# A change to a kernel

A Trainium2 kernel in raw Bass. Each change is traced through the code before it is run; then its result is given, and at the end why.

## The inputs

From the reference program:

~~~python
D_MODEL = 1024
BATCH = 1
SEQ = 256
DEPTH = 2
HEAD_DIM = 64
BRANCH_WIDTH = D_MODEL
N_BRANCH = 3
SSM_INNER = BRANCH_WIDTH
SSM_HEAD_DIM = 64
SSM_HEADS = SSM_INNER // SSM_HEAD_DIM
SSM_GROUPS = 4
SSM_HEADS_PER_GROUP = SSM_HEADS // SSM_GROUPS
SSM_STATE = 128
SSM_CONV_DIM = SSM_INNER + 2 * SSM_GROUPS * SSM_STATE
CONV_WIDTH = 4
SSD_CHUNK = 128
SWA_HEADS = BRANCH_WIDTH // HEAD_DIM
SWA_KV_HEADS = 4
SWA_GROUP = SWA_HEADS // SWA_KV_HEADS
SWA_WINDOW = 128
SWA_BLOCK = 128
FOX_HEADS = BRANCH_WIDTH // HEAD_DIM
FOX_BLOCK = 128
ROPE_THETA = 10000.0
NORM_EPS = 1e-6
IN_SIZES = (SSM_CONV_DIM, SSM_INNER, SSM_HEADS,
            SWA_HEADS * HEAD_DIM, SWA_KV_HEADS * HEAD_DIM, SWA_KV_HEADS * HEAD_DIM, BRANCH_WIDTH,
            FOX_HEADS * HEAD_DIM, FOX_HEADS * HEAD_DIM, FOX_HEADS * HEAD_DIM, FOX_HEADS, BRANCH_WIDTH,
            N_BRANCH * D_MODEL)
N_IN = sum(IN_SIZES)
DEPTH_2 = 1
MEM_LEN = 256
SSM_WIDTH = 512
SSM_GROUP = 16
SSM_STATE_2 = 64
def setup_inputs(seed=0):
    out = dict(first_inputs(seed))
    for name, value in second_inputs(seed + 1).items():
        if name != "x":
            out[name + "_2"] = value
    return out
def setup_inputs(seed=0):
    import zlib
    import numpy as np
    out = dict(_drawn_inputs(seed))
    spreads = {}
    factors = {'sinks': 3.731,
     'g_mem_2': 8.0,
     'lam_re_2': 64.0,
     'log_dt_2': 173.504,
     'c_im_2': 28.816,
     'g_q_2': 26.126,
     'g_k_2': 35.378,
     'g_qm_2': 6.594,
     'g_km_2': 7.961,
     'b_group_2': 52.976,
     'b_expert_2': 36.951,
     'lam_im_2': 8.0,
     'b_re_2': 8.0,
     'b_im_2': 8.0,
     'c_re_2': 8.0,
     'w_glu_2': 4.385,
     'g_ffn_2': 6.909}
    for name, (base, spread) in spreads.items():
        noise = np.random.default_rng([zlib.crc32(name.encode()), seed]).standard_normal(out[name].shape)
        drawn = base * np.exp(spread * noise) if base else spread * noise
        out[name] = __import__('jax').numpy.asarray(drawn.astype(out[name].dtype))
    for name, factor in factors.items():
        out[name] = (out[name] * factor).astype(out[name].dtype)
    return out
~~~

## The kernel

This version passes the check below. Parts that the changes do not touch are left out, as marked.

~~~python
from contextlib import ExitStack
from dataclasses import dataclass
import itertools
import numpy as np
import concourse.bass as bass
from concourse import mybir
F32 = mybir.dt.float32
F32R = mybir.dt.float32r
BF16 = mybir.dt.bfloat16
I32 = mybir.dt.int32
ALU = mybir.AluOpType
ACT = mybir.ActivationFunctionType
AX = mybir.AxisListType.X
ADD, SUB, MUL, MAX, MIN = ALU.add, ALU.subtract, ALU.mult, ALU.max, ALU.min
P = 128
D = 1024
S = 256
T = S // P
# ... lines 19 to 27 left out
CH = 512
# ... lines 29 to 39 left out
N_IN2 = GATES2 + 3 * D
SG, SH, SN = 32, 16, 64
ST = SG * SN // P
# ... lines 43 to 50 stand in the diff
SLOT_QUARTERS = SLOTS // 256
LAST_START = [SLOTS - (P // 2 if paired else P) for paired in PAIRED]
UNITS_OF = 12
N_UNITS = UNITS_OF * BLOCKS
RING, LOOK = 8, 6
# ... lines 56 to 82 left out
def braid(main, **sides):
    for side, pieces in BRAID:
        next(sides[side])
        for _ in range(pieces):
# ... lines 87 to 100 left out
class Own:
# ... lines 102 to 104 left out
    def did(self, inst, sem=None, value=None):
        sem = self.sem if sem is None else sem
        if value is None:
            value = self.n.get(sem.name, 0) + 1
        self.n[sem.name] = value
        inst.then_inc(sem, 1)
        self.last = (sem, value)
# ... lines 112 to 152 left out
def build(nc, d, out):
    ctx = ExitStack()
    with ctx:
# ... lines 156 to 159 left out
        def over_tile(name, cols, tile, skip=0, dt=F32R):
            return nc.alloc_sbuf_tensor_at(name, [P, cols], dt, offset=starts[tile] + 4 * skip)
# ... lines 162 to 164 left out
        in_ident, in_consts, in_cols, in_rows, in_mem, in_pos = (sem("in_" + n) for n in ("ident", "consts", "cols", "rows", "mem", "pos"))
# ... lines 166 to 173 left out
        full = [sem(f"full{i}") for i in range(8)]
# ... lines 175 to 188 left out
        in_moe = [sem(f"in_moe{i}") for i in range(6)]
# ... lines 190 to 195 left out
        consts = sb("consts", 1280)
# ... lines 197 to 201 left out
        R = [sb(f"r{i}", T * D) for i in range(11)]
        w_raw = sb("w_raw", 6 * PK * CH)
        w_halves = [(sb(f"w_hi{i}", PK * CH, F32R), sb(f"w_lo{i}", PK * CH, F32R)) for i in range(4)]
        bias_rows = [sb(f"bias{i}", CH) for i in range(2)]
# ... lines 206 to 208 left out
        scratch = [sb(f"scratch{i}", CH) for i in range(4)]
# ... lines 210 to 213 left out
        selmask = sb("selected_mask", T * S, BF16)
        bank_all = ctx.enter_context(nc.psum_tensor("bank", [P, 8 * CH], F32))
        banks = [bank_all[:, i * CH:(i + 1) * CH] for i in range(8)]
        ident, upto, ones_gt = consts[:, 0:128], consts[:, 128:256], consts[:, 256:512]
        ones, above = consts[:, 256:384], consts[:, 384:512]
# ... lines 219 to 274 left out
        def split(tag, src, pair, n_k, ready=None, heads=None, col0=None, whole=False):
            scaled_splits[0] += col0 is not None and not whole
            return Split(tag, src, pair, n_k, ready, heads, col0, scaled_splits[0], whole)
        def cols_of(tag, w, c0, n, dst3, dcol, kind="plain", scale=None, lhs=hT, whole=False):
            got = []
            for o in range(0, n, CH):
                m = min(CH, n - o)
                got.append(Chunk((tag, o // CH), lhs, w[:, c0 + o:c0 + o + m], KD, m, kind,
                                 dst=lambda t, o=o, m=m: dst3[:, t, dcol + o:dcol + o + m], scale=scale, whole=whole))
            return got
        def mix_of(tag, y3, n_k, wg, wp, bias, first, lhs=None, **ready):
            whole = n_k < KD
            yk = lhs if lhs is not None else (y_all[:, 0:n_k, :],) if whole else tuple(a[:, 0:n_k, :] for a in yT)
            hk = (h_all,) if whole else hT
            sp = None if y3 is None else split(tag, y3, yk, n_k, whole=whole, **ready)
            got = []
            for i, n0 in enumerate(range(0, D, CH)):
                got.append(Chunk((tag, "gate", i), hk, wg[:, n0:n0 + CH], KD, CH, "gate", bias=None if bias is None else bias[:, n0:n0 + CH],
                                 split=sp if i == 0 else None, whole=whole))
                got.append(Chunk((tag, "branch", i), yk, wp[:, n0:n0 + CH], n_k, CH, "branch", first=first, needs=sp,
                                 dst=lambda t, n0=n0: m3[:, t, n0:n0 + CH], whole=whole))
            return got
        def out_of(tag, w, ready, whole=False, scale=None):
# ... lines 298 to 329 left out
        for l in range(LAYERS):
# ... lines 331 to 334 left out
            thin = Chunk(("narrow", l), hT, d["w_narrow"][l], KD, NARROW, "turned", dst=scratch[0][0:NARROW, 0:S], pk=KD)
# ... lines 336 to 348 left out
            L.append(e)
# ... lines 350 to 368 left out
        def gate_place(tag):
            if tag == "dsa":
                return lambda n, t: scratch[2 * n + t][:, :]
            tile = R[{"mem": 7, "ssm": 5}[tag]]
            return lambda n, t: tile[:, (2 * n + t) * CH:(2 * n + t + 1) * CH]
        def mix2(i, tag, y3, wup, lhs=None, first=False, **ready):
            yk, place = (y_all[:, 0:4, :],) if lhs is None else lhs, gate_place(tag)
            sp = None if y3 is None else split((tag, 2), y3, yk, 4, whole=True, **ready)
# ... lines 377 to 389 left out
        pieces = []
        def add_pieces(c):
            if c.pk == KD:
                pieces.append((c.src.rearrange("p (k n) -> p k n", k=KD), c.n, KD))
                return
            for k0 in range(0, c.n_k, PK):
                pieces.append((c.src[k0 * P:(k0 + PK) * P, :].rearrange("(k p) n -> p k n", p=P), c.n, PK))
# ... lines 397 to 402 left out
        n_halved = len(pieces)
# ... lines 404 to 406 left out
        def first_unit(x):
            return 0 if x == 0 else UNITS_OF * x - 4
        def units_in(x):
            return 8 if x == 0 else UNITS_OF if x < BLOCKS else 4
        def step_of(u):
            return (0, u) if u < 8 else (1 + (u - 8) // UNITS_OF, (u - 8) % UNITS_OF)
        def whole_unit(u):
            x, i = step_of(u)
            return PAIRED[x - 1] and x > 0 and (i >= 8 or x == BLOCKS)
        halved_units = [u for u in range(N_UNITS) if not whole_unit(u)]
        halved_before = list(itertools.accumulate((not whole_unit(u) for u in range(N_UNITS)), initial=0))
# ... lines 418 to 421 left out
            return hi[:, c:c + D], lo[:, c:c + D]
        def halves_due(u):
# ... lines 424 to 433 stand in the diff
        windows = [tuple(by_k(over_tile(f"window_{n}{i}", KD * P, *window_at[n, i])[:, :], KD) for n in ("hi", "lo")) for i in range(2)]
        def stationary(x):
# ... lines 436 to 447 left out
        slots = over_tile("slots", T * SLOTS, "scratch0")[:, :].rearrange("p (t s) -> p t s", t=T)
        router = by_k(R[1][:, 0:KD * (NGRP + EXP)], KD)
# ... lines 450 to 457 stand in the diff
        position = bias_rows[1][:, 240:244]
# ... lines 459 to 465 stand in the diff
        start_i = bias_rows[1][:, 384:384 + BLOCKS].bitcast(I32)
        row_i = bias_rows[1][:, 424:424 + BLOCKS].bitcast(I32)
        unit_row, lane, index_row = consts[:, 1088:1216], consts[:, 1267:1268], consts[:, 1218:1250]
        counting, stacked = consts[:, CH:2 * CH], consts[:, CH:CH + P // 2]
# ... lines 470 to 472 left out
        def halves(n):
            hi, lo = w_halves[n % 4]
            _, cols, k = pieces[n]
            return tuple(a[:, 0:k * cols].rearrange("p (k n) -> p k n", k=k) for a in (hi, lo))
        def raw_of(n):
            c = (n % 6) * PK * CH
            _, cols, k = pieces[n]
            return w_raw[:, c:c + k * cols].rearrange("p (k n) -> p k n", k=k)
        acc, used_at, last_pv = {}, {}, {}
# ... lines 482 to 491 left out
        def tensor_program(e):
# ... lines 493 to 506 left out
            def transposes(key, blocks, width=4, first=0):
                for g, b0 in enumerate(range(0, len(blocks), width), first):
# ... lines 509 to 511 left out
                    done.then_inc(full[b], 1)
            def blocks_of(y3, n_k):
                return [y3[:, t, k * P:(k + 1) * P] for t in range(T) for k in range(n_k)]
            def do_split(s):
                if s.ready is not None and not s.by_columns:
                    e.wait_ge(*s.ready)
                w = width_of(s)
                for g, _, k in groups_of(s):
                    t = g % T if s.by_columns else g * w // s.n_k
                    if s.heads is not None:
# ... lines 522 to 527 left out
            def await_split(s, group=None):
                if group is not None:
                    await_drained(("split", s.tag, group))
                elif s.col0 is None or s.whole:
# ... lines 532 to 549 left out
            def used(n, inst):
                inst.then_inc(w_used, 1)
                n_used[0] += 1
                used_at[n] = (w_used, n_used[0])
            def dense(chunks):
                for c in chunks:
                    if c.split is not None:
                        do_split(c.split)
                    by_columns = c.needs is not None and c.needs.by_columns
                    if c.needs is not None:
                        await_split(c.needs, 1 if by_columns else None)
                    if c.out == "turned":
# ... lines 562 to 565 left out
                        done.then_inc(full[b], 1)
                        used_at[n] = (full[b], acc[(c.name, 0)][1])
                        yield
                        continue
                    if c.whole:
                        mine = []
                        for i in range(T * c.n_k // PK):
# ... lines 573 to 575 left out
                            if t == 0:
                                mine.append(whole_piece())
# ... lines 578 to 583 left out
                            if k0 + PK == c.n_k:
                                done.then_inc(full[b], 1)
                                used_at[n] = (full[b], acc[(c.name, t)][1])
                            elif t == T - 1:
# ... lines 588 to 592 left out
                    if c.bias is not None:
                        slot = n_bias[0] % 2
                        n_bias[0] += 1
                        e.wait_ge(in_bias[slot], 16 * ((n_bias[0] + 1) // 2))
                        for t, (b, bank) in enumerate(got):
                            done = e.matmul(bank[:, 0:c.n], inverse[:, t * P:(t + 1) * P], bias_halves[slot][:, 0:c.n], start=True, stop=False)
                        done.then_inc(bias_used, 1)
                    for k0 in range(0, c.n_k, c.pk):
                        if c.halved is not None and k0 in (0, 4):
# ... lines 602 to 606 left out
                        for t, (b, bank) in enumerate(got):
                            for k in range(PK):
                                kk = k0 + k
                                done = product(bank[:, 0:c.n], tuple(a[:, kk, t * P:(t + 1) * P] for a in c.lhs), (hi[:, k, :], lo[:, k, :]),
                                               kk == 0 and c.bias is None, kk == c.n_k - 1)
                            if ends:
                                done.then_inc(full[b], 1)
                        if ends:
                            used_at[n] = (full[got[1][0]], acc[(c.name, 1)][1])
# ... lines 616 to 618 left out
            def attention(tag, units, heads, dv, keys_of, products, rest, v_of, p_buf, pT_buf):
                per_bank = min(CH // dv, heads)
                filled = {}
                for i in range(len(units) + 2):
                    if i < len(units):
# ... lines 624 to 629 left out
                        for j in range(2):
                            last[j].then_inc(full[got[j][0]], 1)
                    if 1 <= i <= len(units):
# ... lines 633 to 640 left out
                        done.then_inc(full[b], 1)
                    if i >= 2:
# ... lines 643 to 646 left out
                        for j in range(2):
# ... lines 648 to 659 left out
                            if filled[g] == per_bank:
                                done.then_inc(full[b], 1)
                    yield
            def mamba(l):
                for half in range(2):
                    await_drained((((f"xbc{half}", l), 1), 1))
                    transposes(("raw", l, half), blocks_of(xbc[half], KD))
                    if half == 0:
# ... lines 668 to 671 left out
                        done.then_inc(full[b], 1)
# ... lines 673 to 682 left out
                e.matmul(bank[:, 16:32], upto, adt[:, 1, :], start=True, stop=True).then_inc(full[b], 1)
# ... lines 684 to 686 left out
                for g in range(0, GROUPS, 2):
# ... lines 688 to 690 left out
                    done.then_inc(full[b], 1)
                yield
                for t in range(T):
# ... lines 694 to 696 left out
                    done.then_inc(full[b], 1)
                yield
                todo = [(t, g) for t in range(T) for g in range(GROUPS)]
                for n in range(len(todo) + 1):
                    if n < len(todo):
# ... lines 702 to 706 left out
                        done.then_inc(full[b], 1)
                    if n >= 1:
# ... lines 709 to 718 left out
                        done.then_inc(full[b], 1)
# ... lines 720 to 742 left out
            def forget(l):
# ... lines 744 to 751 left out
                done.then_inc(full[b], 1)
# ... lines 753 to 799 left out
            def sparse():
# ... lines 801 to 805 left out
                for t in range(T):
                    for par in range(2):
# ... lines 808 to 811 left out
                        done.then_inc(full[b], 1)
# ... lines 813 to 817 left out
                def masks(h, t, dst):
                    return e.matmul(dst, idbf[:, :], selmask[:, t * S:(t + 1) * S], start=False, stop=True)
# ... lines 820 to 832 left out
            def ssm():
# ... lines 834 to 836 left out
                def inputs(u):
                    k, j2 = divmod(u, 2)
                    e.wait_ge(in_b[k % 2], 32 * (k // 2 + 1))
                    for w in range(2):
# ... lines 841 to 843 left out
                        done.then_inc(full[b], 1)
                def outputs(k):
# ... lines 846 to 852 left out
                    done.then_inc(full[b], 1)
# ... lines 854 to 866 left out
                for k in range(0, 4, 2):
# ... lines 868 to 871 left out
                    done.then_inc(full[b], 1)
# ... lines 873 to 877 left out
            def route_quarter(q):
# ... lines 879 to 885 left out
                if q == 3:
                    done.then_inc(full[b], 1)
# ... lines 888 to 898 left out
            def moe():
                gate_up, down, turned, chosen_banks, misc = Banks([0, 1]), Banks([2, 3]), Banks([4]), Banks([5, 6]), Banks([7])
                route_quarter(2)
                turn_quarter(3)
                route_quarter(3)
# ... lines 904 to 916 stand in the diff
                def select(q, f, ring=chosen_banks):
                    i, half = divmod(f, 2)
# ... lines 919 to 923 left out
                    done.then_inc(full[b], 1)
                def turn_hidden(x):
# ... lines 926 to 938 left out
                    done.then_inc(full[b], 1)
# ... lines 940 to 946 left out
                for x in range(BLOCKS + 1):
                    for i in range(units_in(x)):
                        u = first_unit(x) + i
# ... lines 950 to 959 left out
                        if i == units_in(x) - 4 and x:
                            await_drained(("hid", x - 1))
# ... lines 962 to 968 stand in the diff
                        else:
                            e.wait_ge(m_lo, halved_before[u] + 1)
# ... lines 971 to 980 left out
                            else:
                                k = i % 4
                                for n, (b, bank) in enumerate(got):
                                    done = product(bank[:, :], tuple(a[:, k * P:(k + 1) * P] for a in hid_t[(x - 1) % 2]),
# ... lines 985 to 991 stand in the diff
            for l in range(LAYERS):
                weave(dense(L[l]["first"]), first(l), n_pieces(L[l]["first"]), FIRST, 0)
# ... lines 994 to 1012 left out
        def vector_program(v):
# ... lines 1014 to 1016 left out
            def await_full(key):
                b, n = acc[key]
                v.wait_ge(full[b], n)
# ... lines 1020 to 1025 left out
            def ts(out_, a, s1, s2, op0, op1=None, sem=None, value=None):
                o.did(v.tensor_scalar(out_, a, s1, s2, op0) if op1 is None else v.tensor_scalar(out_, a, s1, s2, op0, op1), sem, value)
            def stt(out_, a, s1, b, op0, op1, sem=None, value=None):
                o.did(v.scalar_tensor_tensor(out_, a, s1, b, op0, op1), sem, value)
            def rsqrt(r, x, scale, tmp, by=None):
                var, guess = (var_made, rs_guess) if by is None else by
                ts(x, x, scale, EPS, MUL, ADD, var)
                v.wait_ge(guess, nx(guess))
                for _ in range(1 if by is None else 2):
# ... lines 1035 to 1053 left out
            def split_half(s, half):
                for j in range(T):
# ... lines 1056 to 1059 left out
                    tt(by_k(scratch[2 + j][:, :], 4), by_k(bank[:, :], 4), bc(small_cols[:, s.col0 + 4 * half:s.col0 + 4 * half + 4], P), MUL, drained[b], n)
                for j in range(T):
                    hi, lo = (a[:, 4 * half:4 * half + 4, j * P:(j + 1) * P] for a in s.pair)
                    v.wait_ge(half_made, nx(half_made))
                    tt(lo, by_k(scratch[2 + j][:, :], 4), hi.bitcast(F32), SUB, split_made)
# ... lines 1065 to 1076 left out
            def do_split(s):
                groups = list(groups_of(s))
                w = width_of(s)
                if s.whole:
                    for g, (dst,), k in groups if s.col0 is not None else ():
# ... lines 1082 to 1084 left out
                if s.col0 is None:
# ... lines 1086 to 1090 left out
                for g in range(len(groups) + 1):
                    if g < len(groups):
# ... lines 1093 to 1096 left out
                        tt(by_k(scratch[2 + g % 2][:, 0:w * P], w), by_k(bank[:, 0:w * P], w), bc(small_cols[:, s.col0 + k:s.col0 + k + w], P), MUL, drained[b], n)
                    if g:
                        hi, lo = groups[g - 1][1]
                        v.wait_ge(half_made, nx(half_made))
                        tt(lo, by_k(scratch[2 + (g - 1) % 2][:, 0:w * P], w), hi.bitcast(F32), SUB, split_made)
            def evict(c, tiles):
                for t in tiles if c.out != "turned" else ():
                    if c.out == "silu":
                        e_t = scratch[n_silu[0] % 2]
# ... lines 1106 to 1109 left out
                    elif c.out == "branch" and c.whole:
# ... lines 1111 to 1119 left out
                    elif c.out == "branch":
                        await_drained(((c.name[0], "gate", c.name[2]), t))
                        b, n, bank = await_full((c.name, t))
                        if c.first:
                            stt(c.dst(t), scratch[2 + t][:, :], 1.0, bank[:, :], ADD, MUL, drained[b], n)
                        else:
                            stt(scratch[2 + t][:, :], scratch[2 + t][:, :], 1.0, bank[:, :], ADD, MUL, drained[b], n)
                            o.prev()
                            tt(c.dst(t), c.dst(t), scratch[2 + t][:, :], ADD, merged_ready)
                    elif c.out == "residual":
# ... lines 1130 to 1135 left out
            def feed(upto):
                while n_fed[0] <= min(upto, n_halved - 1):
# ... lines 1138 to 1173 left out
            def mamba(l):
# ... lines 1175 to 1177 left out
                offset = small_cols[:, col["conv_b"]:col["conv_b"] + 16]
# ... lines 1179 to 1459 left out
            def sparse():
# ... lines 1461 to 1497 left out
                for t in range(T):
# ... lines 1499 to 1529 left out
                    ts(selmask[:, t * S:(t + 1) * S], isc, -1.0, -NEG, ADD, MUL, sel_ready)
# ... lines 1531 to 1627 left out
            def first_of_highest(x, m, top, hot, key):
                order = consts[:, 1056:1056 + m].unsqueeze(1).to_broadcast([P, T, m])
# ... lines 1630 to 1639 left out
            def low_half(n):
                v.wait_ge(m_hi, n + 1)
                hi, lo = unit_halves(n)
                tt(lo, unit_raw(halved_units[n]), hi.bitcast(F32), SUB, m_lo)
# ... lines 1644 to 1647 left out
                tt(gained[:, t, cols], x3[:, t, cols], gain_row[:, cols], MUL, gained_made)
            def bridge():
                yield
# ... lines 1651 to 1656 stand in the diff
                gain_quarter(1)
                yield
                gain_quarter(2)
                yield
            def route():
# ... lines 1662 to 1689 left out
                over_groups(second, h2)
                tt(hot1, hot1, hot2, ADD)
                o.prev()
                over_groups(chosen, h1)
# ... lines 1694 to 1700 stand in the diff
                stt(key, total, 64.0, key, MUL, ADD)
                stt(key_col, total_col, 64.0, lane[0:EXP, :], MUL, ADD)
# ... lines 1703 to 1711 left out
                for i, col in enumerate((lane[0:EXP, :], count_col)):
                    ts(order_cols[:, EXP + i * BLOCKS:EXP + (i + 1) * BLOCKS], block_rank[0:EXP, :], rank_col, col, ALU.is_equal, MUL, order_in)
# ... lines 1714 to 1720 stand in the diff
                o.prev()
                tt(tok(place), tok(bank[:, 0:T * EXP]), offset.unsqueeze(1).to_broadcast([P, T, EXP]), ADD, drained[b], n)
                tt(count_all, by_rank[:, EXP + BLOCKS:EXP + 2 * BLOCKS], block_skip, SUB)
                tt(offset_all, by_rank[:, EXP + 2 * BLOCKS:EXP + 3 * BLOCKS], block_skip, ADD, drained[bo], no)
                o.prev()
                tt(placed, both, place.unsqueeze(1).to_broadcast([P, 2, T * EXP]), MUL)
# ... lines 1727 to 1739 left out
            def starts():
                tt(start_f, offset_all, block_last, MIN)
                o.prev()
                o.did(v.tensor_copy(start_i, start_f), starts_ready)
                tt(before, offset_all, start_f, SUB)
                o.prev()
                tt(beyond, before, count_all, ADD)
# ... lines 1747 to 1754 left out
            def low_quarter(q):
                half, t = QUARTERS[q]
                dst, src = quarter_of(q)
                v.wait_ge(ht_hi_made, q + 1)
                stt(dst[1], src, row_r[:, t:t + 1], dst[0].bitcast(F32), MUL, SUB, ht_lo_made)
# ... lines 1760 to 1778 left out
            def move_window(x):
# ... lines 1780 to 1783 left out
                start = v.value_load(start_i[0:1, x:x + 1], min_val=0, max_val=LAST_START[x])
                if x >= 2:
                    v.wait_ge(m_used, first_unit(x - 2) + 8)
                v.tensor_copy(window_parts(x)[1], xs[1][:, :, bass.DynSlice(start, SLOTS - LAST_START[x])]).then_inc(window_lo, 1)
            def moe():
# ... lines 1789 to 1815 stand in the diff
                            v.wait_ge(drained[bg], ng)
                            bu, nu = acc[("up", y)]
                            v.wait_ge(m_used, first_unit(y) + 8)
# ... lines 1819 to 1822 left out
                        if x and i == (3 if x < BLOCKS else 0):
                            b, n, bank = await_full(("hid", x - 1))
                            v.wait_ge(hid_hi_made, x)
                            hi, lo = hid_t[(x - 1) % 2]
                            if PAIRED[x - 1]:
# ... lines 1828 to 1837 stand in the diff
                            move_window(x + 1)
                        if (x, i) == (1, 5):
# ... lines 1840 to 1850 left out
            def first(l):
# ... lines 1852 to 1858 left out
                if l == 0:
                    v.wait_ge(in_ident, 16)
                    v.wait_ge(in_consts, 16)
                    o.did(v.tensor_copy(maskbf[:, 0:3 * P], consts[:, 512:896]))
                    o.did(v.tensor_copy(picks[:, :], consts[:, 1250:1267]))
# ... lines 1864 to 1897 left out
        def scalar_program(a):
# ... lines 1899 to 1902 left out
            def await_full(key):
                b, n = acc[key]
                a.wait_ge(full[b], n)
# ... lines 1906 to 1909 left out
            def feed(upto):
                while n_fed[0] <= min(upto, n_halved - 1):
# ... lines 1912 to 1914 left out
                    if n >= 4:
                        a.wait_ge(*used_at[n - 4])
# ... lines 1917 to 1932 left out
            def split_half(s, half):
                for j in range(T):
                    await_drained(("split", s.tag, 2 * half + j))
                    a.copy(s.pair[0][:, 4 * half:4 * half + 4, j * P:(j + 1) * P], by_k(scratch[2 + j][:, :], 4)).then_inc(half_made, 1)
            def do_split(s):
                w = width_of(s)
                if s.whole:
                    for g, (dst,), k in groups_of(s) if s.col0 is None else ():
                        b, bank = await_full(("split", s.tag, g))
                        if s.scale is None:
# ... lines 1943 to 1946 left out
                for g, (hi, lo), k in groups_of(s):
                    if s.col0 is None:
                        b, bank = await_full(("split", s.tag, g))
                        a.copy(hi, by_k(bank[:, 0:w * P], w)).then_inc(half_made, 1)
                    else:
                        await_drained(("split", s.tag, g))
                        a.copy(hi, by_k(scratch[2 + g % 2][:, 0:w * P], w)).then_inc(half_made, 1)
            def evict(c, tiles):
# ... lines 1955 to 1960 left out
                for t in tiles:
                    if c.out == "plain":
# ... lines 1963 to 1965 left out
                        else:
                            by = row_r if c.scale is None else row_q
                            a.mul(c.dst(t), bank[:, 0:c.n], by[:, t:t + 1]).then_inc(drained[b], 1)
                    elif c.out == "silu":
# ... lines 1970 to 1972 left out
                        a.activation(scratch[len(silus) % 2][:, 0:c.n], bank[:, 0:c.n], ACT.Tanh, scale=row_h[:, t:t + 1]).then_inc(tanh_made, 1)
                        silus.append((c.name, t))
                    elif c.out == "gate" and c.whole:
                        b, bank = await_full((c.name, t))
                        a.activation(c.dst(t), bank[:, :], ACT.Tanh, scale=0.5).then_inc(drained[b], 1)
                    elif c.out == "gate":
                        if gate_free[t] is not None:
                            a.wait_ge(*gate_free[t])
                        if t == 0 and c.split is not None and c.split.col0 is not None and not c.split.whole:
                            a.wait_ge(split_made, 4 * c.split.order)
                        b, bank = await_full((c.name, t))
                        a.activation(scratch[2 + t][:, :], bank[:, :], ACT.Tanh, scale=row_h[:, t:t + 1]).then_inc(drained[b], 1)
# ... lines 1985 to 2170 left out
            def move_window(x):
# ... lines 2172 to 2175 left out
                start = a.value_load(start_i[0:1, x:x + 1], min_val=0, max_val=LAST_START[x])
                if x >= 2:
                    a.wait_ge(m_used, first_unit(x - 2) + 8)
# ... lines 2179 to 2185 stand in the diff
                    await_full(("router",))
                a.copy(unit_halves(n)[0], unit_raw(u)).then_inc(m_hi, 1)
# ... lines 2188 to 2210 left out
            def moe():
                square_quarter(3).then_inc(squares_summed, 1)
                a.wait_ge(token_factor, 1)
# ... lines 2214 to 2221 stand in the diff
                    for i in range(units_in(x)):
                        u = first_unit(x) + i
# ... lines 2224 to 2237 left out
                        for n in halves_due(u):
                            high_half(n)
# ... lines 2240 to 2246 stand in the diff
                            move_window(x + 1)
                        if x < BLOCKS and i == 5:
                            b, n = acc[("gate", x)]
                            a.wait_ge(m_used, first_unit(x) + 4)
# ... lines 2251 to 2309 left out
        def pool_program(g):
# ... lines 2311 to 2324 left out
            def gate_biases(upto):
                every = [c for l in range(LAYERS) for c in L[l]["forget"] + L[l]["last"] if c.bias is not None]
                for c in every[n_bias[0]:upto]:
# ... lines 2328 to 2332 left out
            def scale_quarter(k):
                c0, c1 = quarter_mats(k)[2:4]
                tmc = [r[:, :].rearrange("p (i c) -> p i c", i=4) for r in bias_rows]
# ... lines 2336 to 2348 left out
            def braided():
                g.wait_ge(bias_used, sum(c.bias is not None for e in L for c in e["forget"] + e["last"]))
# ... lines 2351 to 2377 left out
            for l in range(LAYERS):
                per = len([c for c in L[l]["forget"] + L[l]["last"] if c.bias is not None])
# ... lines 2380 to 2389 left out
        def sync_program(s):
            n_piece, n_fed = [0], [0]
            def feed(upto):
                while n_fed[0] <= min(upto, len(pieces) - 1):
                    n = n_fed[0]
                    n_fed[0] += 1
                    if n >= 6 + n_halved:
                        s.wait_ge(*used_at[n - 6])
                    elif n >= 6:
                        s.wait_ge(w_lo, n - 5)
                    s.dma_start(raw_of(n), pieces[n][0]).then_inc(in_raw[n % 6], 16)
# ... lines 2401 to 2429 left out
            def ssm():
                yield
                for u in range(8):
                    if u in (1, 3):
                        for w in range(2):
                            b, n = acc[("bu", u // 2, 1, w)]
                            s.wait_ge(full[b], n)
                        load_b(u // 2 + 2)
                    if u in (3, 5):
                        b, n = acc[("ys", (u - 3) // 2)]
                        s.wait_ge(full[b], n)
# ... lines 2441 to 2451 left out
            s.dma_start(ident, d["consts"][:, 0:P]).then_inc(in_ident, 16)
# ... lines 2453 to 2456 left out
            s.dma_start(consts[:, P:1280], d["consts"][:, P:1280]).then_inc(in_consts, 16)
# ... lines 2458 to 2471 left out
            s.wait_ge(full[b], n)
# ... lines 2473 to 2475 left out
                load_b(k)
                load_c(k)
# ... lines 2478 to 2495 stand in the diff
                wr = R[1][:, 0:KD * n_r].rearrange("p (k n) -> p k n", k=KD)
                s.dma_start(wr[:, :, 0:NGRP], d["w_group"].rearrange("(k p) n -> p k n", p=P)).then_inc(in_router, 16)
# ... lines 2498 to 2500 left out
                s.dma_start(counting, d["consts"][:, 1280:1280 + CH]).then_inc(in_counting, 16)
                s.dma_start(bias_rows[0][:, 0:3 * BLOCKS], d["consts"][:, 1280 + CH:1280 + CH + 3 * BLOCKS]).then_inc(in_blocks, 16)
                b, n = acc[("split", ("mem", 2), 1)]
                s.wait_ge(full[b], n)
# ... lines 2505 to 2517 stand in the diff
            s.wait_ge(stored, 16 * T)
def shape_constants():
# ... lines 2520 to 2543 left out
    c[:, 1280 + CH:] = BLOCK_RANK + BLOCK_SKIP + LAST_START
    return c
def kernel(**inputs):
# ... lines 2547 to 2552 left out
    def add(v):
        c0 = sum(x.shape[1] for x in cols)
        cols.append(v.reshape(-1, P).T)
        return c0
    for l in range(LAYERS):
# ... lines 2558 to 2560 left out
        at.append(e)
    e = {n: add(a[n + "_2"][0]) for n in ("g_mem", "g_mix", "g_ffn", "lam_re", "lam_im", "d_skip")}
    e["log_dt"] = add(np.repeat(a["log_dt_2"][0], SN))
    at.append(e)
    rows, rat = [], []
    def addr(v):
        r0 = sum(len(x) for x in rows)
        rows.append(v.reshape(-1))
        return r0
    for l in range(LAYERS):
        rat.append(addr(a["dt_bias"][l]))
# ... lines 2572 to 2576 left out
    rat.append(e)
# ... lines 2578 to 2587 left out
    arrays = {"x": a["x"][0], "w_in": a["w_in"], "w_proj": a["w_proj"], "w_out": a["w_out"],
              "consts": shape_constants(), "cols": np.concatenate(cols, 1), "rows": np.concatenate(rows)[None, :],
# ... lines 2590 to 2596 left out
    for n in ("w_mem_kv", "w_glu", "w_up_ssm", "w_up_dsa", "w_up_mem", "w_group", "w_expert", "w_gate", "w_up", "w_down"):
        arrays[n] = a[n + "_2"][0]
    feed, d = {}, {}
    for n, v in arrays.items():
        v = np.ascontiguousarray(v)
        feed["in_" + n] = v
        d[n] = nc.dram_tensor("in_" + n, v.shape, mybir.dt.from_np(v.dtype), kind="ExternalInput").ap()
    d["cols_at"], d["rows_at"] = at, rat
    d["gate_rows"] = nc.dram_tensor("gate_rows", (3, LAYERS * 3 * D), F32R, kind="Internal").ap()
    d["y_rows"] = nc.dram_tensor("y_rows", (2 * S, D), F32, kind="Internal").ap()
    out = nc.dram_tensor("out_x", (S, D), F32, kind="ExternalOutput").ap()
# ... lines 2608 to 2610 left out
~~~

## The check

Each version is built for the chip and then run in the instruction-level simulator with its race detector on. The run must end, and the outputs must be finite and agree with the reference within bounds. A version can fail by a data race, a semaphore race, a deadlock, NaN or inf, wrong values, a read of memory that it has not written, or a refusal by the build. The simulator fills memory that was never written with NaN and refuses most reads of bytes that still belong to an earlier tile.

## Change 1, to the kernel above

~~~diff
--- before.py
+++ after.py
@@ -43,8 +43,8 @@
 TOPK = min(256, S // 4)
 EXP, FF = 32, 512
 NGRP, EPG = 4, 8
-BLOCK_RANK = [0, 0, 1, 1, 2, 2] + list(range(3, EXP))
-BLOCK_SKIP = [0, P, 0, P, 0, P] + [0] * (EXP - 3)
+BLOCK_RANK = [0, 0, 1, 1, 2, 3, 4, 5, 6, 2] + list(range(7, EXP))
+BLOCK_SKIP = [0, P, 0, P, 0, 0, 0, 0, 0, P] + [0] * (EXP - 7)
 BLOCKS = len(BLOCK_RANK)
 PAIRED = [min(S, 2 * S // (r + 1)) - skip <= P // 2 for r, skip in zip(BLOCK_RANK, BLOCK_SKIP)]
 SLOTS = 2 * S
@@ -424,10 +424,13 @@
             return range(*(min(halved_before[u + i] + LOOK, len(halved_units)) for i in range(2)))
         def slot_of(i):
             return R[8 + i][:, :] if i < 3 else w_raw[:, (i - 3) * 2 * D:(i - 2) * 2 * D]
+        def load_of(u):
+            x, i = step_of(u)
+            return (i // 2, x) if x < BLOCKS and i < 8 else (4 + i % 4 // 2, x - 1)
         def unit_raw(u):
-            return slot_of((u // 2) % 6)[:, (u % 2) * D:(u % 2 + 1) * D]
+            return slot_of(load_of(u)[0])[:, (u % 2) * D:(u % 2 + 1) * D]
         def fill_steps(x):
-            return (3, 4, 5, 6, 7) if x == 0 else (1, 3, 5) if x == 1 else ()
+            return (6, 7) if x == 0 else (0, 1, 2, 3, 4, 5) if x == 1 else ()
         ht = [tok(over_tile(f"ht_{n}", T * D, f"r{2 + i}")[:, :]) for i, n in enumerate(("hi", "lo"))]
         xs = tuple(by_k(over_tile(f"xs_{n}", KD * SLOTS, f"r{4 + 2 * j}")[:, :], KD) for j, n in enumerate(("hi", "lo")))
         window_at = {("hi", 0): ("r2", 0), ("lo", 0): ("r2", D), ("hi", 1): ("scratch2", 0), ("lo", 1): ("r0", D)}
@@ -450,8 +453,10 @@
         gain_row = R[1][:, D:2 * D]
         block_rank, block_skip, block_last = (bias_rows[0][:, i * BLOCKS:(i + 1) * BLOCKS] for i in range(3))
         count, offset = bias_rows[0][:, 108:140], bias_rows[0][:, 140:172]
-        chosen, second = (bias_rows[0][:, 240 + 64 * i:304 + 64 * i] for i in range(2))
-        both = bias_rows[0][:, 240:368].rearrange("p (c e) -> p c e", c=2)
+        chosen_bf = nc.alloc_sbuf_tensor_at("chosen", [P, 2 * T * EXP], BF16, offset=starts["bias0"] + 4 * 240)
+        chosen, second = (chosen_bf[:, i * T * EXP:(i + 1) * T * EXP] for i in range(2))
+        upto_bf, ones_bf = selmask[:, 0:P], selmask[:, P:2 * P]
+        both = chosen_bf[:, :].rearrange("p (c e) -> p c e", c=2)
         place = bias_rows[0][:, 368:432]
         key = bias_rows[0][:, 432:464]
         placed = bias_rows[1][:, 112:240].rearrange("p (c e) -> p c e", c=2)
@@ -459,7 +464,7 @@
         start_f, before, beyond = (bias_rows[1][:, 248 + 36 * i:248 + 36 * i + BLOCKS] for i in range(3))
         key_col, rank_col, count_col, offset_col = (bias_rows[1][0:EXP, 460 + i:461 + i] for i in range(4))
         expert_i = bias_rows[1][:, 464:464 + BLOCKS].bitcast(I32)
-        offset_all, count_all = (scratch[2][:, 224 + 36 * i:224 + 36 * i + BLOCKS] for i in range(2))
+        offset_all, count_all = (bias_rows[0][:, c:c + BLOCKS] for c in (304, 172))
         order_cols = scratch[2][0:EXP, 0:EXP + 3 * BLOCKS]
         ahead, ahead_count = scratch[2][0:EXP, 160:192], scratch[2][0:EXP, 192:224]
         position_i = bias_rows[1][:, 376:380].bitcast(I32)
@@ -904,13 +909,13 @@
                 e.wait_ge(mask_ready, 1)
                 b, bank = take(misc, ("count",))
                 m0, m1 = chosen[:, 0:EXP], chosen[:, EXP:2 * EXP]
-                e.matmul(bank[:, 0:EXP], upto, m0, start=True, stop=True)
-                e.matmul(bank[:, EXP:2 * EXP], ones, m0, start=True, stop=False)
-                e.matmul(bank[:, EXP:2 * EXP], upto, m1, start=False, stop=True)
-                e.matmul(bank[:, 2 * EXP:3 * EXP], ones, m0, start=True, stop=False)
-                e.matmul(bank[:, 2 * EXP:3 * EXP], ones, m1, start=False, stop=True)
-                e.matmul(bank[0:EXP, 3 * EXP:3 * EXP + 1], m0, ones[:, 0:1], start=True, stop=False)
-                e.matmul(bank[0:EXP, 3 * EXP:3 * EXP + 1], m1, ones[:, 0:1], start=False, stop=True).then_inc(full[b], 1)
+                e.matmul(bank[:, 0:EXP], upto_bf, m0, start=True, stop=True)
+                e.matmul(bank[:, EXP:2 * EXP], ones_bf, m0, start=True, stop=False)
+                e.matmul(bank[:, EXP:2 * EXP], upto_bf, m1, start=False, stop=True)
+                e.matmul(bank[:, 2 * EXP:3 * EXP], ones_bf, m0, start=True, stop=False)
+                e.matmul(bank[:, 2 * EXP:3 * EXP], ones_bf, m1, start=False, stop=True)
+                e.matmul(bank[0:EXP, 3 * EXP:3 * EXP + 1], m0, ones_bf[:, 0:1], start=True, stop=False)
+                e.matmul(bank[0:EXP, 3 * EXP:3 * EXP + 1], m1, ones_bf[:, 0:1], start=False, stop=True).then_inc(full[b], 1)
                 e.wait_ge(order_in, 4)
                 b, bank = take(turned, ("order",))
                 e.matmul(bank[:, 0:EXP + 3 * BLOCKS], ones[0:EXP, :], order_cols, start=True, stop=True).then_inc(full[b], 1)
@@ -962,7 +967,7 @@
                             got = [take(down, ("down", x - 1, n)) for n in range(2)]
                         if whole_unit(u):
                             k, raw = i % 4, unit_raw(u)
-                            e.wait_ge(in_moe[(u // 2) % 6], 16 * (u // 12 + 1))
+                            e.wait_ge(in_moe[load_of(u)[0]], 16 * (load_of(u)[1] + 1))
                             for n, (b, bank) in enumerate(got):
                                 done = e.matmul(bank[0:P // 2, :], hid_whole[(x - 1) % 2][:, k * P // 2:(k + 1) * P // 2],
                                                 raw[:, n * CH:(n + 1) * CH], start=k == 0, stop=k == 3)
@@ -985,7 +990,7 @@
                                                    (hi[:, n * CH:(n + 1) * CH], lo[:, n * CH:(n + 1) * CH]), k == 0, k == 3)
                         done.then_inc(m_used, 1)
                         if i in fill_steps(x):
-                            f = 5 * x + fill_steps(x).index(i)
+                            f = 2 * x + fill_steps(x).index(i)
                             if f == 0:
                                 e.wait_ge(slots_ready, 2)
                             select(1, f)
@@ -1651,6 +1656,7 @@
                 v.wait_ge(in_router, 32)
                 g_ffn = small_cols[:, COLS2["g_ffn"]:COLS2["g_ffn"] + KD]
                 tt(router, router, bc(g_ffn, NGRP + EXP), MUL, router_ready)
+                o.did(v.tensor_copy(selmask[:, 0:2 * P], consts[:, P:3 * P]))
                 yield
                 v.wait_ge(in_gain, 16)
                 gain_quarter(0)
@@ -1694,7 +1700,6 @@
                 o.prev()
                 o.did(v.tensor_copy(key, index_row), mask_ready)
                 low_quarter(0)
-                low_quarter(1)
                 v.wait_ge(in_blocks, 16)
                 b, n, bank = await_full(("count",))
                 total, total_col = bank[:, T * EXP:(T + 1) * EXP], bank[0:EXP, 3 * EXP:3 * EXP + 1]
@@ -1714,7 +1719,7 @@
                 o.prev()
                 ts(order_cols[:, 0:EXP], ident[0:EXP, 0:EXP], offset_col, None, MUL, sem=order_in)
                 ts(order_cols[:, EXP + 2 * BLOCKS:EXP + 3 * BLOCKS], block_rank[0:EXP, :], rank_col, offset_col, ALU.is_equal, MUL, order_in)
-                low_quarter(2)
+                low_quarter(1)
                 bo, no, by_rank = await_full(("order",))
                 o.did(v.tensor_copy(expert_i, by_rank[:, EXP:EXP + BLOCKS]), order_ready)
                 o.did(v.tensor_copy(offset, by_rank[:, 0:EXP]))
@@ -1789,27 +1794,25 @@
                 route()
                 v.wait_ge(in_counting, 16)
                 slots_of(0)
+                low_quarter(2)
                 low_quarter(3)
                 fill(0, 1)
                 fill(0, 3)
                 low_half(0)
                 fill(0, 5)
+                low_half(1)
                 fill(0, 7)
-                low_half(1)
+                for n in range(2, LOOK):
+                    low_half(n)
                 slots_of(1)
                 tt(stacked, ident[:, 0:P // 2], ident[:, P // 2:P], ADD, stacked_made)
-                low_half(2)
                 starts()
-                for n in range(3, LOOK):
-                    low_half(n)
                 weighing = weights()
                 next(weighing)
                 late = []
                 for x in range(BLOCKS + 1):
                     for i in range(units_in(x)):
                         u = first_unit(x) + i
-                        for n in halves_due(u):
-                            low_half(n)
                         y = x if i == 8 else 0 if (x, i) == (1, 0) else None
                         if y is not None and y < BLOCKS:
                             bg, ng = acc[("gate", y)]
@@ -1828,10 +1831,12 @@
                                 tt(hid_whole[(x - 1) % 2], gate_t[(x - 1) % 2], bank[:, FF // 2:FF], MUL, drained[b], n)
                             else:
                                 tt(lo[:, :], bank[:, :], hi[:, :].bitcast(F32), SUB, drained[b], n)
+                        for n in halves_due(u):
+                            low_half(n)
                         if late and late[0][0] <= u:
                             fill(*late.pop(0)[1])
                         if i in fill_steps(x):
-                            f = 5 * x + fill_steps(x).index(i)
+                            f = 2 * x + fill_steps(x).index(i)
                             if f % 2:
                                 late.append((u + 1, (1, f)))
                         if i == (8 if x else 4) and x + 1 < BLOCKS:
@@ -2179,7 +2184,7 @@
                 a.copy(window_parts(x)[0], xs[0][:, :, bass.DynSlice(start, SLOTS - LAST_START[x])]).then_inc(window_hi, 1)
             def high_half(n):
                 u = halved_units[n]
-                a.wait_ge(in_moe[(u // 2) % 6], 16 * (u // 12 + 1))
+                a.wait_ge(in_moe[load_of(u)[0]], 16 * (load_of(u)[1] + 1))
                 if n >= RING:
                     a.wait_ge(m_used, halved_units[n - RING] + 1)
                 elif n == 0:
@@ -2214,8 +2219,10 @@
                 for q in range(len(QUARTERS)):
                     high_quarter(q)
                 for f in range(0, 8, 2):
+                    if f == 6:
+                        high_half(0)
                     fill(0, f)
-                for n in range(LOOK):
+                for n in range(1, LOOK):
                     high_half(n)
                 late = []
                 for x in range(BLOCKS + 1):
@@ -2240,7 +2247,7 @@
                         if late and late[0][0] <= u:
                             fill(*late.pop(0)[1])
                         if i in fill_steps(x):
-                            f = 5 * x + fill_steps(x).index(i)
+                            f = 2 * x + fill_steps(x).index(i)
                             if f % 2 == 0:
                                 late.append((u + 1, (1, f)))
                         if i == (8 if x else 4) and x + 1 < BLOCKS:
@@ -2478,18 +2485,16 @@
             run(dense(e2["u"]))
             braid(dense(e2["side"]), S=ssm(), C=idle(14), M=idle(8))
             run(dense(e2["memory"]))
-            n_load = [0]
-            def load_half(expert, kind, j):
-                n = n_load[0]
-                n_load[0] += 1
-                if n >= 6:
-                    u = 2 * (n - 6)
+            def load_half(expert, x, kind, j):
+                slot = 2 * ("w_gate", "w_up", "w_down").index(kind) + j
+                if x:
+                    u = first_unit(x - 1) + 2 * slot if slot < 4 else first_unit(x) + 8 + 2 * j
                     s.wait_ge(*((m_used, u + 2) if whole_unit(u) else (m_lo, halved_before[u + 2])))
-                elif n >= 3:
+                elif slot >= 3:
                     for r in range(2):
-                        s.wait_ge(*used_at[max(m for m in range(len(pieces)) if m % 6 == 2 * (n - 3) + r)])
+                        s.wait_ge(*used_at[max(m for m in range(len(pieces)) if m % 6 == 2 * (slot - 3) + r)])
                 source = d[kind][bass.DynSlice(expert, 1)].rearrange("e (p k) n -> p (e k n)", p=P)
-                s.dma_start(slot_of(n % 6), source[:, j * 2 * D:(j + 1) * 2 * D]).then_inc(in_moe[n % 6], 16)
+                s.dma_start(slot_of(slot), source[:, j * 2 * D:(j + 1) * 2 * D]).then_inc(in_moe[slot], 16)
             def bridge():
                 s.wait_ge(states_ready, 4)
                 n_r = NGRP + EXP
@@ -2505,13 +2510,21 @@
                 yield from idle(len(BRIDGE))
             weave(dense(e2["last"]), bridge(), n_pieces(e2["last"]), BRIDGE)
             s.wait_ge(order_ready, 1)
-            before_it = None
-            for x in range(BLOCKS + 1):
-                expert = s.value_load(expert_i[0:1, x:x + 1], min_val=0, max_val=EXP - 1) if x < BLOCKS else None
-                for y, kind in ((expert, "w_gate"), (expert, "w_up"), (before_it, "w_down")):
-                    for j in range(2 if y is not None else 0):
-                        load_half(y, kind, j)
-                before_it = expert
+            experts = []
+            def load_down(x, j, whole):
+                if 0 <= x < BLOCKS and whole == whole_unit(first_unit(x + 1) + (8 if x + 1 < BLOCKS else 0) + 2 * j):
+                    load_half(experts[x], x, "w_down", j)
+            for x in range(BLOCKS + 2):
+                if x < BLOCKS:
+                    experts.append(s.value_load(expert_i[0:1, x:x + 1], min_val=0, max_val=EXP - 1))
+                    load_half(experts[x], x, "w_gate", 0)
+                    load_half(experts[x], x, "w_gate", 1)
+                for j in range(2):
+                    load_down(x - 2, j, True)
+                    if x < BLOCKS:
+                        load_half(experts[x], x, "w_up", j)
+                for j in range(2):
+                    load_down(x - 1, j, False)
             for t in range(T):
                 s.wait_ge(x_final, t + 1)
                 s.dma_start(out[t * P:(t + 1) * P, :], x3[:, t, :]).then_inc(stored, 16)
~~~

### Trace

1. Hunks in order.
 - Block tables: rank 2's second block moves from index 5 to index 9.
 - `load_of`, `unit_raw`, `fill_steps`: each half matrix gets a fixed slot among six, and `in_moe` is indexed by slot. Second-half selections spread over (0,6), (0,7), (1,0..5).
 - `chosen`/`second` become BF16 at bias0 columns 240..304. `upto_bf`/`ones_bf` sit in `selmask`. `offset_all` moves to bias0 304 and `count_all` to 172.
 - TensorE: counting matmuls in bf16, a new `in_moe` wait for whole units, new `f`.
 - VectorE: a copy into `selmask`, `low_quarter` and `low_half` reordered.
 - ScalarE: `high_half(0)` moves before `fill(0, 6)`.
 - SyncE: `load_half` waits and load order rewritten.

2. Tables. The length is 10 + 25 = 35 for both, so BLOCKS stays 35. PAIRED: ranks 0 and 1 give 256 and 128 rows, rank 2 gives 170, ranks 3 to 6 give 128, 102, 85, 73, all false. Index 9 gives 170 - 128 = 42, true, and rank 7 gives 64, true. So blocks 0..8 are full and 9..34 paired.
 Does running rank 2's tail after ranks 3..6 spoil their rows? The kernel computes `before = offset_all - start_f` and `beyond = before + count_all`, bounds on both sides of the window. Their consumer is left out. The clamp to `block_last` already forces a lower bound and `beyond` supplies the upper one, so block order does not show as a dependence.

3. Unit mapping. u=0: (0,0), slot 0, load 0. u=16: (1,8), slot 4, load 0. u=19: (1,11), slot 5, load 0. u=416: (35,0), slot 4, load 34. u=419: slot 5, load 34. `first_unit(x)` = 12x-4 is even, so `u % 2` still picks the right half.

4. Load sequence, each slot in expert order? Down of block y loads in iteration y+1 when halved (y=0..8) and in iteration y+2 when whole (y=9..34). Slot 4 gets y=8 in iteration 9, y=9 in iteration 11, y=34 in iteration 36. `range(BLOCKS + 2)` reaches 36, so all 35 loads occur once, in order. The wait `16 * (load + 1)` matches.
 Two loads of one slot cannot be in flight together, because the later waits for the earlier one's reader. That respects the Trainium skill's DMA page on completion semaphores.

5. Overwrite guards. For slots 0..3, block x waits on step x-1, units 2·slot and 2·slot+1. `halved_before[u + 2]` counts the low half of u+1, and `low_half` itself waits `m_hi`, so both raw readers are done. For slots 4 and 5, `first_unit(x) + 8 + 2 * j` is down of x-1. At x=9 that unit is halved (PAIRED[8] false), giving an `m_lo` wait. At x=10 it is whole, giving `m_used >= u + 2`, which covers both matmul units. At x=0, slots 3..5 wait `used_at` for pieces 0..5 mod 6, as slots 3..5 did by load number before. Closed.

6. Can the SyncE queue block on something behind it?
 - Halved region: at (x,i) VectorE makes the low half six units ahead. Down (x,8) is due at (x,2). Its load follows gate x and up x, whose waits (x-1,1..7) are met, and waits (x-1,9), made at (x-1,3).
 - Boundary: gate 11 j=0,1 wait (10,1) and (10,3), made at (9,7) and (9,9). Down 9 then waits `m_lo` for (9,9), made at (9,3). TensorE needs it at (10,8).
 - Paired region: (x,0) is due at (x-1,2), (x,4) at (x-1,6), (x,6) at (x,0). Before up x j=0 stands down(x-2) j=0, waiting for `m_used` at (x-2,9). TensorE passes that using down(x-3), loaded one iteration earlier. No cycle.
 - End: down 34 waits for units (34,8..11), which use down 33, loaded in iteration 35.

7. VectorE now drains hidden values before its halves. At (x,3) it waits `("hid", x - 1)` and `hid_hi_made`, with low halves already made five units beyond the current one. At (x,8) it waits for gate and up, which need units through (x,7) only. At (1,0) halves through n=13 exist and `m_used` 8 needs units 0..7. ScalarE's `high_half` looks back eight ring entries: at (x,2) paired, that is (x,0). No ring hold arises.

8. Fills. x=0 gives f=0,1 at u=6,7. x=1 gives 2..7 at u=8..13. ScalarE drains f=0,2,4,6 at u=7,9,11,13. VectorE drains 1,3,5,7 at u=8,10,12,14. On the two-bank ring select 2 needs 0 (u=7), select 3 needs 1 (VectorE u=8, after gate/up of block 0, already finished), select 5 at u=11 needs 3 (u=10). At u=11 VectorE waits hid 0, with select 3 drained by then. The last selection stays at (1,5), and `move_window(2)` stays at (1,8). ScalarE's ring wait by then covers unit 14, after select 7, before window 0 overlays r2.

9. Prologue. VectorE: fill 1, fill 3, low 0, fill 5, low 1, fill 7. `low_half(0)` needs `high_half(0)`, after ScalarE's fill 4. Select 4 needs at most 0..3 drained, all before. `low_half(1)` needs fill 6, whose select needs at most 0..5 drained, all before. No cycle. `low_quarter(2)` and `(3)` precede `fill(0, 1)`. Any hidden TensorE wait on `ht_lo_made` before ordering is not printed.

10. Bf16 operands. All counting matmuls now take bf16 on both sides, with 0/1 values exact and fp32 accumulation. `both` (bf16) times `place` (fp32) is a legal VectorE read. Who writes `upto_bf`? `v.tensor_copy(selmask[:, 0:2 * P], consts[:, P:3 * P])` writes `upto` then `ones`, 256 columns of 512. Does TensorE see it? It waits `mask_ready`. The copy increments VectorE's own semaphore, and later `o.prev()` waits on a higher count come before the `mask_ready` copy, so it is covered. The sparse mask matmuls read `selmask` long before, and VectorE has since waited on later TensorE results.
 `over_groups` is left out; a reduction into bf16 there could be refused, yet a 0/1 outer product is what its arguments suggest.

11. Bias0 layout: tables 0..105, count 108..140, offset 140..172, `count_all` 172..207, bf16 240..304, `offset_all` 304..339, place 368..432, key 432..464. No printed overlap. Old `second` ended at 368 and now ends at 304, so `offset_all` does not touch it before `placed` reads it. Users of 172..240 in left-out lines are not visible. Leaving scratch2 also takes `count_all` out of window 1's bytes.

12. Is a register kept too long? `experts[x-2]` is used two iterations later, so three values live instead of two. The printed lines show no limit near that.

13. Weighing. No fault followed from the printed lines. The riskiest new access is the raw down load into slots 4 and 5, read directly by TensorE. `s.wait_ge(*((m_used, u + 2) if whole_unit(u) else ...))` closes its overwrite and `in_moe[load_of(u)[0]]` its read. Remaining doubt is hidden use of bias0 172..240, `over_groups` with bf16, and hidden waits. The forecast is a pass.

Verdict before the run: it passes the check (chance of passing: 77 in 100).

### Result

The version passed the check. It also gave the right result on a Trainium2 chip.

## Why change 1 passed

A near version failed with a data race:

~~~text
RaceCondition: Single-core race (core 0)
WRITE(window_hi1_70) without proper synchronization with prior op READ(scratch2) which is DVE instruction #1514, but this WRITE is only synchronized with DVE instructions through #1512.
Prior Instruction I-12462 : DVE TensorTensor wait:S[dve]>=802 out=[dt.float32@bias1_set+320:[[512, 128], [1, 35]]] in=[dt.float32@bias1_set+284:[[512, 128], [1, 35]], dt.float32@scratch2_set+260:[[512, 128], [1, 35]]] op=AluOpType.add  update:S[dve]++1
[cut]
~~~

From that version to this one:

~~~diff
--- before.py
+++ after.py
@@ -465,5 +465,5 @@
         key_col, rank_col, count_col, offset_col = (bias_rows[1][0:EXP, 460 + i:461 + i] for i in range(4))
         expert_i = bias_rows[1][:, 464:464 + BLOCKS].bitcast(I32)
-        offset_all, count_all = (scratch[2][:, 224 + 36 * i:224 + 36 * i + BLOCKS] for i in range(2))
+        offset_all, count_all = (bias_rows[0][:, c:c + BLOCKS] for c in (304, 172))
         order_cols = scratch[2][0:EXP, 0:EXP + 3 * BLOCKS]
         ahead, ahead_count = scratch[2][0:EXP, 160:192], scratch[2][0:EXP, 192:224]
~~~

The easiest place to break is the end of `starts()`. The copy into `start_i` carries `starts_ready`; after it come `tt(before, ...)` and `tt(beyond, before, count_all, ADD)`. ScalarE's `move_window(1)` needs the start value and writes window 1, whose high half lies on scratch2, so `starts_ready` does not cover those two later operations.

The message names this pair: the add reads bias1 column 284 (`before`) and scratch2 column 260 (`count_all`) and writes column 320 (`beyond`). It is instruction #1514, while the window write is ordered only through #1512, likely the copy. The rule is from the message and the code: a wait covers the producer up to its increment, nothing later.

The line `for c in (304, 172)` puts `offset_all` and `count_all` in bias0, outside every window. Column 304 is free because bf16 `chosen` and `second` now end there.

The kernel before the change also kept `count_all` in scratch2. There selection 0 came after unit 3, and TensorE's unit 3 waits for `m_lo` 4, so for `low_half(3)`, which stood after `starts()`. ScalarE drained that selection at unit 4, ahead of `move_window(1)` (the waits inside `fill` are not printed, so that link is likely). Change 1 moves the first selection to unit 6 and puts every `low_half` below `LOOK` before `starts()`, which removes that order.

The trace in hindsight. The forecast was right. Step 11 decided it in passing: leaving scratch2 "takes `count_all` out of window 1's bytes". It did not see why that was needed: no step read `starts()` against `move_window(1)`, or noticed that the new fill steps and low-half order remove the old protection. Steps 9, 10 and 11 left doubts on unprinted lines: waits on `ht_lo_made`, `over_groups` writing bf16, and users of bias0 172..240. The result settles these for the checker, and the chip run gave the right result. Step 12's register doubt is settled by the build.

To carry over. When work is reordered around a signal that is raised before its producer's last operations, check that operands those operations still read do not lie in memory the signalled engine overwrites, and find which incidental wait had been ordering them.
